# A change to a kernel

A Trainium2 kernel in Tile for eight cores. Each change is traced through the code before it is run; then its result is given, and at the end why.

## The inputs

From the reference program:

~~~python
D_MODEL = 2048
BATCH = 1
SEQ = 256
DEPTH = 1
GDN_HEADS = 8
GDN_HEAD_DIM = 128
GDN_WIDTH = GDN_HEADS * GDN_HEAD_DIM
CONV_WIDTH = 4
GDN_CHUNK = 64
MOBA_HEADS = 8
MOBA_HEAD_DIM = 128
MOBA_WIDTH = MOBA_HEADS * MOBA_HEAD_DIM
MOBA_BLOCK = 256
MOBA_TOPK = 3
MOBA_QCHUNK = 128
NORM_EPS = 1e-6
NEG_INF = -1e30
SPLITS = (3 * GDN_WIDTH, GDN_WIDTH, GDN_HEADS, GDN_HEADS, 3 * MOBA_WIDTH, MOBA_WIDTH, D_MODEL, D_MODEL)
IN_WIDTH = 3 * GDN_WIDTH + GDN_WIDTH + 2 * GDN_HEADS + 3 * MOBA_WIDTH + MOBA_WIDTH + 2 * D_MODEL
kernel_name = "hybrid_gdn_moba_gated_merge"
_drawn_inputs = setup_float32
def setup_float32(seed: int = 0) -> dict:
    key = jax.random.key(0)
    ks = jax.random.split(key, 12)
    f32 = jnp.float32
    x = jax.random.normal(ks[0], (BATCH, SEQ, D_MODEL), f32)
    pre_norm_w = 1.0 + 0.05 * jax.random.normal(ks[1], (DEPTH, D_MODEL), f32)
    w_in = jax.random.normal(ks[2], (DEPTH, D_MODEL, IN_WIDTH), f32) * (D_MODEL ** -0.5)
    conv_w = jax.random.normal(ks[3], (DEPTH, CONV_WIDTH, 3 * GDN_WIDTH), f32) * (CONV_WIDTH ** -0.5)
    a_log = jnp.log(jax.random.uniform(ks[4], (DEPTH, GDN_HEADS), f32, minval=1.0, maxval=16.0))
    dt = jnp.exp(jax.random.uniform(ks[5], (DEPTH, GDN_HEADS), f32, minval=np.log(1e-3), maxval=np.log(1e-1)))
    dt_bias = dt + jnp.log(-jnp.expm1(-dt))
    gdn_norm_w = 1.0 + 0.05 * jax.random.normal(ks[6], (DEPTH, GDN_HEAD_DIM), f32)
    w_branch_a = jax.random.normal(ks[7], (DEPTH, GDN_WIDTH, D_MODEL), f32) * (GDN_WIDTH ** -0.5)
    w_branch_b = jax.random.normal(ks[8], (DEPTH, MOBA_WIDTH, D_MODEL), f32) * (MOBA_WIDTH ** -0.5)
    w_out = jax.random.normal(ks[9], (DEPTH, D_MODEL, D_MODEL), f32) * (D_MODEL ** -0.5)
    post_norm_w = 1.0 + 0.05 * jax.random.normal(ks[10], (DEPTH, D_MODEL), f32)
    return {"x": x, "pre_norm_w": pre_norm_w, "w_in": w_in, "conv_w": conv_w, "a_log": a_log,
            "dt_bias": dt_bias, "gdn_norm_w": gdn_norm_w, "w_branch_a": w_branch_a,
            "w_branch_b": w_branch_b, "w_out": w_out, "post_norm_w": post_norm_w}
def setup_float32(seed=0):
    import zlib
    import numpy as np
    out = dict(_drawn_inputs(seed))
    spreads = {}
    factors = {}
    for name, (base, spread) in spreads.items():
        noise = np.random.default_rng([zlib.crc32(name.encode()), seed]).standard_normal(out[name].shape)
        drawn = base * np.exp(spread * noise) if base else spread * noise
        out[name] = __import__('jax').numpy.asarray(drawn.astype(out[name].dtype))
    for name, factor in factors.items():
        out[name] = (out[name] * factor).astype(out[name].dtype)
    return out
def setup_inputs():
    return {k: jnp.asarray(v).astype(jnp.bfloat16) for k, v in setup_float32(0).items()}
~~~

## The kernel

This version passes the check below.

~~~python
from concourse import mybir
import concourse.bass as bass
from concourse.libnrt import (
    TRN2_NUM_CORES_PER_NODE as NODE,
    PhysicalAddress,
    get_dma_mask_from_physical,
    logical_to_physical_core_id,
)
from concourse.kernels.custom_comms.operand import DstId, remote_transfer
ALU = mybir.AluOpType
ACTF = mybir.ActivationFunctionType
AX = mybir.AxisListType
BF = mybir.dt.bfloat16
F32 = mybir.dt.float32
F16 = mybir.dt.float16
SYNC = mybir.DependencyInfo(mybir.DependencyClass.Sync, mybir.DependencyReason.DATA)
NEG = -1e30
EPS = 1e-6
MESH = ("core_a", "core_b", "hbm")
def input_shard_spec():
    return {
        "w_branch_a": (None, None, MESH),
        "w_branch_b": (None, None, MESH),
        "w_out": (None, None, MESH),
        "post_norm_w": (None, MESH),
        "a_log": (None, MESH),
        "dt_bias": (None, MESH),
    }
def pair_plan(node_id_4):
    phys = [logical_to_physical_core_id(lg, node_id_4, trn_type="TRN2") for lg in range(NODE)]
    out = {}
    for lg, ps in enumerate(phys):
        taken, writes = 0, []
        for pd in phys[lg - lg % 2:lg - lg % 2 + 2]:
            free = get_dma_mask_from_physical(ps, pd) & ~taken
            mine = [e for e in range(16) if free >> e & 1][:8]
            assert len(mine) == 8
            m = sum(1 << e for e in mine)
            taken |= m
            writes.append((pd, m))
        out[ps] = (lg % 2, writes)
    return out
def root_plan(node_id_4):
    phys = [logical_to_physical_core_id(lg, node_id_4, trn_type="TRN2") for lg in range(NODE)]
    out = {}
    for lg, ps in enumerate(phys):
        pd = phys[lg - lg % 8]
        free = get_dma_mask_from_physical(ps, pd)
        mine = [e for e in range(16) if free >> e & 1][:8]
        assert len(mine) == 8
        out[ps] = (lg % 8, pd, sum(1 << e for e in mine))
    return out
def kernel(tc, ins, outs):
    nc = tc.nc
    x = ins["x"][0]
    w_in = ins["w_in"][0].rearrange("(k p) c -> p k c", p=128)
    groups = [list(range(8))]
    pairs = [pair_plan(i) for i in range(2)]
    roots = [root_plan(i) for i in range(2)]
    n_arms = NODE if pairs[0] == pairs[1] and roots[0] == roots[1] else 4 * NODE
    with tc.sbuf_pool(name="sb", bufs=1) as sb, tc.psum_pool(name="ps", bufs=1) as ps, tc.manual_schedule():
        mixer(tc, nc, ins, outs, x, w_in, groups, pairs, roots, n_arms, sb, ps)
def mixer(tc, nc, ins, outs, x, w_in, groups, pairs, roots, n_arms, sb, ps):
    def T(shape, dt, name, **kw):
        return sb.tile(shape, dt, name=name, **kw)
    BUFS = {"tr": 1, "pj": 3, "g": 4}
    def P(shape, tag, name, dt=F32):
        return ps.tile(shape, dt, name=name, tag=tag, bufs=BUFS[tag])
    flying = []
    def load(out, in_, depth=3, eng=nc.sync):
        d = eng.dma_start(out=out, in_=in_)
        if len(flying) >= depth:
            e = flying[-depth]
            tc.add_manual_dep(d.ins, e.ins.name, SYNC, reason="DMA turn")
        flying.append(d)
        return d
    nc.scalar.preload_act_table_set("natural_log_exp_and_others")
    prow = T([16, 128], BF, "prow")
    nc.scalar.dma_start(out=prow[:], in_=ins["pre_norm_w"][0].rearrange("(k p) -> k p", p=128))
    xt = T([128, 2, 2048], BF, "xt")
    xr = x.rearrange("(t p) d -> p t d", p=128)
    def load_x(c, eng):
        load(xt[:, :, c * 512:(c + 1) * 512], xr[:, :, c * 512:(c + 1) * 512], 8, eng)
    load_x(0, nc.sync)
    load_x(1, nc.sync)
    load_x(2, nc.sync)
    load_x(3, nc.sync)
    pid = nc.sync.partition_id()
    par = pid % 2
    pc0 = (pid // 2) * 256
    W = {}
    def load_w(name, col, parts, depth=3):
        if name not in W:
            W[name] = T([128, 16, 256], BF, name)
        for q in parts:
            load(W[name][:, 4 * q:4 * q + 4, :], w_in[:, 4 * q:4 * q + 4, bass.ds(col, 256)], depth)
    load_w("w1", pc0 + 1024 + par * 1024, range(4), 8)
    wba = T([128, 16, 16], BF, "wba")
    load(wba[:], w_in[:, :, 4096:4112], 8)
    sc2 = T([1, 2], BF, "sc2")
    nc.sync.dma_start(out=sc2[:, 0:1], in_=ins["a_log"][:, :])
    nc.sync.dma_start(out=sc2[:, 1:2], in_=ins["dt_bias"][:, :])
    load_w("w2", pc0 + par * 3072, range(4), 5)
    load_w("w3", pc0 + 4112 + par * 1024, range(4))
    load_w("w4", pc0 + 4112 + 2048 + par * 1024, range(4))
    load_w("wga", pid * 256 + 8208, range(4))
    wa = T([128, 8, 256], BF, "wa")
    war = ins["w_branch_a"][0].rearrange("(h p) c -> p h c", p=128)
    wb = T([128, 8, 256], BF, "wb")
    wbr = ins["w_branch_b"][0].rearrange("(h p) c -> p h c", p=128)
    load_w("wgb", pid * 256 + 8208 + 2048, range(4))
    for h in range(2):
        load(wa[:, 4 * h:4 * h + 4, :], war[:, 4 * h:4 * h + 4, :])
    for h in range(2):
        load(wb[:, 4 * h:4 * h + 4, :], wbr[:, 4 * h:4 * h + 4, :])
    wo = T([128, 16, 256], BF, "wo")
    wor = ins["w_out"][0].rearrange("(h p) c -> p h c", p=128)
    for h in range(4):
        load(wo[:, h * 4:(h + 1) * 4, :], wor[:, h * 4:(h + 1) * 4, :])
    pnw = T([128, 256], BF, "pnw")
    load(pnw[:], ins["post_norm_w"][:, :].to_broadcast([128, 256]))
    ones_b = T([128, 128], BF, "ones_b")
    nc.gpsimd.memset(ones_b[:], 1.0)
    identb = T([128, 128], BF, "identb")
    nc.gpsimd.affine_select(out=identb[:], in_=ones_b[:], pattern=[[-1, 128]], compare_op=ALU.is_equal,
                            fill=0.0, base=0, channel_multiplier=1)
    ones_f = T([128, 128], F32, "ones_f")
    nc.vector.memset(ones_f[:], 1.0)
    zb = T([128, 128], BF, "zb")
    nc.vector.memset(zb[:], 0.0)
    half_p = T([128, 2], F32, "half_p")
    nc.vector.memset(half_p[:], 0.5)
    half_n = T([128, 2], F32, "half_n")
    nc.vector.memset(half_n[:], -0.5)
    eps2 = T([128, 2], F32, "eps2")
    nc.vector.memset(eps2[:], EPS)
    rows = T([16, 128], BF, "rows")
    nc.vector.memset(rows[:], 0.0)
    rec = [T([128, 2, 260], BF, f"rec{i}") for i in range(4)]
    nc.vector.memset(rec[0][:, :, 0:4], 0.0)
    nc.vector.memset(rec[1][:, :, 0:4], 0.0)
    ev_a = T([128, 8, 256], BF, "ev_a")
    ev_b = T([128, 8, 256], BF, "ev_b")
    ev_m = T([128, 8, 256], BF, "ev_m")
    ev_n = [T([128, 8, 128], BF, f"ev_n{t}") for t in range(2)]
    ev_y = [T([128, 17, 65], F32, f"ev_y{c}") for c in range(2)]
    for e in ev_y:
        nc.vector.memset(e[:, 0:16, :], 0.0)
        nc.vector.memset(e[:, 16:17, :], 4 * EPS)
    pid_v = nc.vector.partition_id()
    warm = P([128, 128], "g", "warm")
    for i in range(19):
        nc.tensor.matmul(warm[:], lhsT=identb[:], rhs=identb[:], start=(i == 0), stop=(i == 18))
    pid_p = nc.gpsimd.partition_id()
    for s in (1, 2, 0):
        nc.gpsimd.dma_start(out=rows[4 * s:4 * s + 4, :],
                            in_=ins["conv_w"][0][:, bass.ds(pid_p * 128 + s * 1024, 128)])
    nc.gpsimd.dma_start(out=rows[12:13, :], in_=ins["gdn_norm_w"][:, :])
    cc_cm = tc.collective(replica_groups=groups, sems=13,
                          shared_outs=[r[:] for r in (*rec, ev_a, ev_b, ev_m, *ev_n, *ev_y)])
    cc = cc_cm.__enter__()
    tri_b = T([128, 128], BF, "tri_b")
    nc.gpsimd.affine_select(out=tri_b[:], in_=ones_b[:], pattern=[[1, 128]], compare_op=ALU.is_ge,
                            fill=0.0, base=0, channel_multiplier=-1)
    m_incl = T([128, 128], BF, "m_incl")
    nc.gpsimd.affine_select(out=m_incl[:], in_=zb[:], pattern=[[-1, 128]], compare_op=ALU.is_ge,
                            fill=NEG, base=0, channel_multiplier=1)
    tri_s = T([128, 128], F32, "tri_s")
    nc.gpsimd.affine_select(out=tri_s[:], in_=ones_f[:], pattern=[[1, 128]], compare_op=ALU.is_gt,
                            fill=0.0, base=0, channel_multiplier=-1)
    bd = T([128, 128], BF, "bd")
    bv = bd[:].rearrange("p (n b) -> p n b", b=16)
    nc.gpsimd.affine_select(out=bv, in_=ones_b[:].rearrange("p (n b) -> p n b", b=16), pattern=[[-16, 8], [0, 16]],
                            compare_op=ALU.is_ge, fill=0.0, base=0, channel_multiplier=1)
    nc.gpsimd.affine_select(out=bv, in_=bv, pattern=[[16, 8], [0, 16]],
                            compare_op=ALU.is_ge, fill=0.0, base=15, channel_multiplier=-1)
    bdc = T([128, 128], BF, "bdc")
    nc.gpsimd.tensor_tensor(bdc[:], ones_b[:], bd[:], ALU.subtract)
    identh = T([128, 128], F16, "identh")
    nc.gpsimd.tensor_copy(identh[:], identb[:])
    pcol = T([128, 16], F32, "pcol")
    ssx = T([128, 3, 2], F32, "ssx")
    junk = T([128, 1024], BF, "junk")
    hT = T([128, 16, 256], BF, "hT")
    def turn(c):
        pt = P([128, 4, 256], "g", f"pt{c}", BF)
        for k in range(4):
            for t in range(2):
                nc.tensor.transpose(pt[:, k, t * 128:(t + 1) * 128],
                                    xt[:, t, (4 * c + k) * 128:(4 * c + k + 1) * 128], identb[:])
        if c == 0:
            ps_r = P([128, 16], "pj", "ps_r", BF)
            nc.tensor.transpose(ps_r[:], prow[:], identb[0:16, 0:16])
            nc.vector.tensor_copy(pcol[:], ps_r[:])
        nc.vector.tensor_tensor(hT[:, 4 * c:4 * c + 4, :], pt[:],
                                pcol[:, 4 * c:4 * c + 4].unsqueeze(2).to_broadcast([128, 4, 256]), ALU.mult)
        if c != 2:
            c0 = min(c, 2)
            for t in range(2):
                nc.scalar.activation(junk[:, 0:(c + 1 - c0) * 512], xt[:, t, c0 * 512:(c + 1) * 512], ACTF.Square,
                                     scale=2048 ** -0.5, accum_out=ssx[:, c0, t:t + 1])
    first = {}
    def sec0(q):
        for j in range(2):
            if j not in first:
                first[j] = P([128, 256], "pj", f"pp0{j}")
            for k in range(4 * q, 4 * q + 4):
                nc.tensor.matmul(first[j][:], lhsT=W["w1"][:, k, j * 128:(j + 1) * 128], rhs=hT[:, k, :],
                                 start=(k == 0), stop=(k == 15))
    turn(0)
    turn(1)
    turn(2)
    turn(3)
    ms = T([128, 2], F32, "ms")
    ms0 = T([128, 2], F32, "ms0")
    nc.gpsimd.tensor_tensor(ms0[:], ssx[:, 0, :], eps2[:], ALU.add)
    ms1 = T([128, 2], F32, "ms1")
    nc.gpsimd.tensor_tensor(ms1[:], ssx[:, 1, :], ms0[:], ALU.add)
    rstd = T([128, 2], F32, "rstd")
    lnm = T([128, 2], F32, "lnm")
    for t in range(2):
        nc.scalar.activation(lnm[:, t:t + 1], ssx[:, 2, t:t + 1], ACTF.Ln, bias=ms1[:, t:t + 1])
    rhl = T([128, 2, 2], BF, "rhl")
    nc.scalar.activation(rhl[:, 0, :], lnm[:], ACTF.Exp, scale=-0.5)
    nc.scalar.activation(rstd[:], lnm[:], ACTF.Exp, scale=-0.5)
    nc.gpsimd.tensor_tensor(rhl[:, 1, :], rstd[:], rhl[:, 0, :], ALU.subtract)
    sec0(0)
    sec0(1)
    sec0(2)
    ps_c = P([128, 16], "g", "ps_c", BF)
    nc.tensor.transpose(ps_c[:], rows[:], identb[0:16, 0:16])
    ccol = T([128, 16], F32, "ccol")
    nc.vector.tensor_copy(ccol[:], ps_c[:])
    hw = T([128, 1], F32, "hw")
    nc.vector.tensor_scalar(hw[:], ccol[:, 12:13], 0.5, None, op0=ALU.mult)
    ps_rb = P([128, 256], "g", "ps_rb")
    for t in range(2):
        for i in range(2):
            nc.tensor.matmul(ps_rb[:, t * 128:(t + 1) * 128], lhsT=rhl[:, i, t:t + 1].to_broadcast([128, 128]),
                             rhs=identb[:], start=(i == 0), stop=(i == 1))
    rbc = T([128, 256], F32, "rbc")
    nc.scalar.copy(rbc[:], ps_rb[:])
    sec0(3)
    ps_s = P([128, 2], "g", "ps_s")
    nc.tensor.matmul(ps_s[:], lhsT=ones_b[0:1, :], rhs=sc2[:], start=True, stop=True)
    negA = T([128, 1], F32, "negA")
    nc.scalar.activation(negA[:], ps_s[:, 0:1], ACTF.Exp)
    sec = [T([128, 2, 256], BF, f"sec{i}") for i in range(4)]
    def swap(i):
        for arm in tc.SwitchCoreId([mybir.EngineType.Pool], n=n_arms):
            me, writes = pairs[arm.node_id_4 & 1][arm.pa.phys]
            tr = []
            for j, (dst, mask) in enumerate(writes):
                pa = PhysicalAddress.from_phys(dst)
                tr.append(remote_transfer(dst_ids=[DstId(rid=pa.rid, pnc=pa.pnc)], dma_engine_mask=mask,
                                          remote_sem=cc.sems[i].sem, src=sec[i][:, j, :],
                                          dst=rec[i][:, me, 4:260]))
            cc.remote_dma_fused(tr)
        cc.wait_inc(cc.sems[i], 16, acquire=[rec[i][:]])
    def gather(i, dst, src):
        inc = cc.remote_dma_broadcast_einops(dst[:], src[:], remote_sem=cc.sems[i], repeat="R p f -> S p R f")
        cc.wait_inc(cc.sems[i], inc, acquire=[dst[:]])
    for j in range(2):
        nc.vector.tensor_tensor(sec[0][:, j, :], first[j][:], rbc[:], ALU.mult)
    swap(0)
    tga = T([128, 2, 256], F32, "tga")
    tgb = T([128, 2, 256], F32, "tgb")
    def stream():
        pq = [P([128, 256], "pj", f"pp1{j}") for j in range(2)]
        for k in range(16):
            for j in range(2):
                nc.tensor.matmul(pq[j][:], lhsT=W["w2"][:, k, j * 128:(j + 1) * 128], rhs=hT[:, k, :],
                                 start=(k == 0), stop=(k == 15))
                if k == 15:
                    def out(j=j):
                        nc.vector.tensor_tensor(sec[1][:, j, :], pq[j][:], rbc[:], ALU.mult)
                        if j == 1:
                            swap(1)
                    held.append(out)
                yield 1
        for i, w in ((2, "w3"), (3, "w4")):
            for j in range(2):
                p = P([128, 256], "pj", f"pp{i}{j}")
                for k in range(16):
                    nc.tensor.matmul(p[:], lhsT=W[w][:, k, j * 128:(j + 1) * 128], rhs=hT[:, k, :],
                                     start=(k == 0), stop=(k == 15))
                    if k == 15:
                        nc.vector.tensor_tensor(sec[i][:, j, :], p[:], rbc[:], ALU.mult)
                        if j == 1:
                            swap(i)
                    yield 1
        for c in range(2):
            p = P([128, 256], "pj", f"pga{c}")
            for k in range(16):
                nc.tensor.matmul(p[:], lhsT=W["wga"][:, k, c * 128:(c + 1) * 128], rhs=hT[:, k, :],
                                 start=(k == 0), stop=(k == 15))
                if k == 15:
                    g = T([128, 256], F32, f"gga{c}")
                    nc.vector.tensor_tensor(g[:], p[:], rbc[:], ALU.mult)
                    nc.scalar.activation(tga[:, c, :], g[:], ACTF.Tanh, scale=0.5)
                yield 1
        for t, c in ((0, 0), (0, 1), (1, 0), (1, 1)):
            sl = slice(t * 128, (t + 1) * 128)
            if (t, c) != (0, 1):
                p = P([128, 2, 128], "pj", f"pgb{t}{c}")
            for k in range(16):
                nc.tensor.matmul(p[:, c, :], lhsT=W["wgb"][:, k, c * 128:(c + 1) * 128], rhs=hT[:, k, sl],
                                 start=(k == 0), stop=(k == 15))
                if k == 15 and (t, c) != (0, 0):
                    cs = slice(0, 2) if t == 0 else slice(c, c + 1)
                    n = cs.stop - cs.start
                    g = T([128, n, 128], F32, f"ggb{t}{c}")
                    nc.vector.tensor_tensor(g[:], p[:, cs, :], rbc[:, sl].unsqueeze(1).to_broadcast([128, n, 128]),
                                            ALU.mult)
                    nc.scalar.activation(tgb[:, cs, sl], g[:], ACTF.Tanh, scale=0.5)
                yield 0.5
    held = []
    left = stream()
    count = [0]
    def fill(n):
        goal = count[0] + n
        while count[0] < goal:
            done = next(left, 0)
            if not done:
                break
            count[0] += done
    def flush():
        while held:
            held.pop(0)()
    def fill_to(n):
        fill(n - count[0])
    def conv_pool(xp, s, name):
        r = None
        for j in range(4):
            m = T([128, 256], F32, f"cm{j}_{name}")
            nc.gpsimd.tensor_scalar(m[:], xp[:, 1 + j:257 + j], ccol[:, 4 * s + j:4 * s + j + 1], 1.0,
                                    op0=ALU.mult, op1=ALU.mult)
            if r is not None:
                a = T([128, 256], F32, f"ca{j}_{name}")
                nc.gpsimd.tensor_tensor(a[:], r[:], m[:], ALU.add)
                m = a
            r = m
        return r
    ps_ba = P([128, 2, 16], "g", "ps_ba")
    for t in range(2):
        for k in range(16):
            nc.tensor.matmul(ps_ba[:, t, :], lhsT=hT[:, k, t * 128:(t + 1) * 128], rhs=wba[:, k, :],
                             start=(k == 0), stop=(k == 15))
    dtb = T([128, 1], F32, "dtb")
    nc.vector.tensor_copy(dtb[:], ps_s[:, 1:2])
    ba = T([128, 2, 16], F32, "ba")
    for t in range(2):
        nc.vector.tensor_scalar(ba[:, t, :], ps_ba[:, t, :], rstd[:, t:t + 1], None, op0=ALU.mult)
    zg = T([128, 2], F32, "zg")
    nc.vector.tensor_scalar(zg[:], ba[:, :, bass.ds(pid_v + 8, 1)], dtb[:], None, op0=ALU.add)
    pcv = conv_pool(rec[0][:, 1, :], 2, "v")
    ck = [T([128, 256], F32, f"ck{j}") for j in range(4)]
    def tap(j):
        xp = rec[0][:, 0, 1 + j:257 + j]
        if j == 0:
            nc.vector.tensor_scalar(ck[0][:], xp, ccol[:, 4:5], None, op0=ALU.mult)
        else:
            nc.vector.scalar_tensor_tensor(ck[j][:], xp, ccol[:, 4 + j:5 + j], ck[j - 1][:], op0=ALU.mult, op1=ALU.add)
    tap(0)
    zz = T([128, 4], F32, "zz")
    nc.vector.scalar_tensor_tensor(zz[:, 0:2], zg[:], -1.0, zg[:], op0=ALU.mult, op1=ALU.min)
    nc.vector.tensor_scalar(zz[:, 2:4], ba[:, :, bass.ds(pid_v, 1)].rearrange("p a b -> p (a b)"), -1.0, None,
                            op0=ALU.mult)
    zexp = T([128, 4], F32, "zexp")
    nc.scalar.activation(zexp[:], zz[:], ACTF.Exp)
    zln = T([128, 4], F32, "zln")
    nc.scalar.activation(zln[:], zexp[:], ACTF.Ln, bias=1.0)
    for j in range(1, 4):
        tap(j)
    zsp = T([128, 2], F32, "zsp")
    nc.vector.scalar_tensor_tensor(zsp[:], zg[:], 0.0, zln[:, 0:2], op0=ALU.max, op1=ALU.add)
    gcol = T([128, 2], F32, "gcol")
    nc.vector.tensor_scalar(gcol[:], zsp[:], negA[:], -1.0, op0=ALU.mult, op1=ALU.mult)
    ghl = T([128, 2, 2], BF, "ghl")
    nc.vector.tensor_copy(ghl[:, 0, :], gcol[:])
    nc.vector.tensor_tensor(ghl[:, 1, :], gcol[:], ghl[:, 0, :], ALU.subtract)
    beta = T([128, 2], F32, "beta")
    def silu2(pc, name):
        th = T([128, 256], F32, f"th_{name}")
        nc.scalar.activation(th[:], pc[:], ACTF.Tanh, scale=0.5)
        o = T([128, 256], BF, f"cs_{name}")
        nc.vector.scalar_tensor_tensor(o[:], th[:], 1.0, pc[:], op0=ALU.add, op1=ALU.mult)
        return o
    ek = T([128, 256], F32, "ek")
    nc.scalar.activation(ek[:], ck[3][:], ACTF.Exp, scale=-1.0)
    lk = T([128, 256], F32, "lk")
    nc.scalar.activation(lk[:], ek[:], ACTF.Ln, bias=1.0)
    sk = T([128, 256], F32, "sk")
    nc.scalar.activation(sk[:], lk[:], ACTF.Exp, scale=-1.0)
    nc.scalar.activation(beta[:], zln[:, 2:4], ACTF.Exp, scale=-1.0)
    kT = T([128, 256], BF, "kT")
    nc.vector.tensor_tensor(kT[:], sk[:], ck[3][:], ALU.mult)
    sqk = T([128, 256], BF, "sqk")
    nc.scalar.activation(sqk[:], kT[:], ACTF.Square)
    fill(23)
    ps_gc = P([128, 2], "g", "ps_gc")
    for i in range(2):
        nc.tensor.matmul(ps_gc[:], lhsT=tri_b[:], rhs=ghl[:, i, :], start=(i == 0), stop=(i == 1))
    gc = T([128, 2], F32, "gc")
    nc.vector.tensor_copy(gc[:], ps_gc[:])
    pd = P([128, 2, 128], "g", "pd")
    for t in range(2):
        for i in range(2):
            nc.tensor.matmul(pd[:, t, :], lhsT=ghl[:, i, t:t + 1].to_broadcast([128, 128]), rhs=tri_b[:],
                             start=(i == 0), stop=(i == 1))
    dm = T([128, 2, 128], F32, "dm")
    for t in range(2):
        nc.vector.tensor_scalar(dm[:, t, :], pd[:, t, :], gc[:, t:t + 1], 0.0, op0=ALU.subtract, op1=ALU.min)
    de = T([128, 2, 128], F32, "de")
    nc.scalar.activation(de[:], dm[:], ACTF.Exp)
    eg1 = T([128, 1], F32, "eg1")
    nc.scalar.activation(eg1[:], gc[:, 1:2], ACTF.Exp)
    egb = T([128, 128], F32, "egb")
    nc.scalar.activation(egb[:], pd[:, 1, :], ACTF.Exp)
    nc.scalar.preload_act_table_set("exp_and_others")
    fill(8)
    ps_sk = P([128, 2], "g", "ps_sk")
    for t in range(2):
        nc.tensor.matmul(ps_sk[:, t:t + 1], lhsT=sqk[:, t * 128:(t + 1) * 128], rhs=ones_b[:, 0:1],
                         start=True, stop=True)
    ssk = T([128, 2], F32, "ssk")
    nc.vector.tensor_scalar(ssk[:], ps_sk[:], EPS, None, op0=ALU.add)
    rk2 = T([128, 2], F32, "rk2")
    nc.vector.reciprocal(rk2[:], ssk[:])
    cc_ = T([128, 2], F32, "cc_")
    nc.vector.tensor_tensor(cc_[:], rk2[:], beta[:], ALU.mult)
    dd = T([128, 2, 2, 128], F32, "dd")
    nc.vector.tensor_tensor(dd[:, :, 0, :], de[:], tri_s[:].unsqueeze(1).to_broadcast([128, 2, 128]), ALU.mult)
    nk = T([128, 2], F32, "nk")
    nc.gpsimd.tensor_tensor(nk[:], ssk[:], half_p[:], ALU.pow)
    LT = T([128, 2, 128], F16, "LT")
    pg = [P([128, 128], "g", f"pg{t}") for t in range(2)]
    for t in range(2):
        nc.tensor.matmul(pg[t][:], lhsT=kT[:, t * 128:(t + 1) * 128], rhs=kT[:, t * 128:(t + 1) * 128],
                         start=True, stop=True)
        nc.vector.scalar_tensor_tensor(LT[:, t, :], pg[t][:], cc_[:, t:t + 1], dd[:, t, 0, :],
                                       op0=ALU.mult, op1=ALU.mult)
    nc.gpsimd.tensor_tensor(dd[:, :, 1, :], de[:], tri_b[:].unsqueeze(1).to_broadcast([128, 2, 128]), ALU.mult)
    fill(7)
    def bc2(m):
        return m[:].unsqueeze(1).to_broadcast([128, 2, 128])
    pl = P([128, 2, 128], "tr", "pl", F16)
    for t in range(2):
        nc.tensor.transpose(pl[:, t, :], LT[:, t, :], identh[:])
        if t == 0:
            fill(1)
    p1T = T([128, 2, 128], F16, "p1T")
    nc.vector.tensor_tensor(p1T[:], LT[:], bc2(bd), ALU.mult)
    p1 = T([128, 2, 128], F16, "p1")
    nc.vector.tensor_tensor(p1[:], pl[:], bc2(bd), ALU.mult)
    flush()
    fill(4)
    tt0 = T([128, 2, 128], F16, "tt0")
    nN = T([128, 2, 128], F16, "nN")
    cur = [(p1[:, t, :], p1T[:, t, :]) for t in range(2)]
    tt = [tt0[:, t, :] for t in range(2)]
    rhs = [T([128, 128], BF, "rhs0"), T([128, 256], BF, "rhs1")]
    kd0 = T([128, 128], BF, "kd0")
    nkh = T([128, 2], F32, "nkh")
    def power(step):
        nxt = list(cur)
        if step < 3:
            n = 2 if step < 2 else 1
            for t in range(2):
                a, aT = cur[t]
                pp = P([128, 2, 128], "g", f"pw{step}{t}")
                nc.tensor.matmul(pp[:, 0, :], lhsT=aT, rhs=a, start=True, stop=True)
                if n == 2:
                    nc.tensor.matmul(pp[:, 1, :], lhsT=a, rhs=aT, start=True, stop=True)
                o = T([128, 2, 128], F16, f"po{step}{t}")
                nc.scalar.copy(o[:, 0:n, :], pp[:, 0:n, :])
                nxt[t] = (o[:, 0, :], o[:, 1, :])
        if step > 0:
            for t in range(2):
                pp = P([128, 128], "g", f"tw{step}{t}")
                nc.tensor.matmul(pp[:], lhsT=cur[t][0], rhs=tt[t], start=True, stop=True)
                o = T([128, 128], F16, f"to{step}{t}")
                nc.vector.tensor_tensor(o[:], pp[:], tt[t], ALU.add)
                tt[t] = o[:]
        cur[:] = nxt
    power(0)
    nc.vector.tensor_tensor(tt0[:], bc2(identh), p1T[:], ALU.subtract)
    nc.vector.tensor_tensor(nN[:], pl[:], bc2(bdc), ALU.mult)
    nc.vector.tensor_scalar(nkh[:], nk[:], 0.5, None, op0=ALU.mult)
    kcd = T([128, 1], F32, "kcd")
    nc.vector.tensor_tensor(kcd[:], de[:, 0, 127:128], cc_[:, 0:1], ALU.mult)
    pcq = conv_pool(rec[1][:, 0, :], 0, "q")
    th_v = T([128, 256], F32, "th_v")
    nc.scalar.activation(th_v[:], pcv[:], ACTF.Tanh, scale=0.5)
    fill(5)
    power(1)
    vT = T([128, 256], BF, "vT")
    nc.vector.scalar_tensor_tensor(vT[:], th_v[:], 1.0, pcv[:], op0=ALU.add, op1=ALU.mult)
    pk = P([128, 2, 128], "tr", "pk", BF)
    for t in range(2):
        nc.tensor.transpose(pk[:, t, :], kT[:, t * 128:(t + 1) * 128], identb[:])
    nc.scalar.activation(kd0[:], pk[:, 0, :], ACTF.Copy, scale=kcd[:])
    nc.scalar.activation(rhs[1][:, 128:256], pk[:, 1, :], ACTF.Copy, scale=eg1[:])
    fill(6)
    power(2)
    fill(4)
    pv = P([128, 2, 128], "tr", "pv", BF)
    for t in range(2):
        nc.tensor.transpose(pv[:, t, :], vT[:, t * 128:(t + 1) * 128], identb[:])
    for t in range(2):
        nc.scalar.activation(rhs[t][:, 0:128], pv[:, t, :], ACTF.Copy, scale=nkh[:, t:t + 1])
    fill(2)
    power(3)
    fill(7)
    xs, ys = [], []
    for t in range(2):
        px = P([128, 2, 128], "g", f"px{t}")
        nc.tensor.matmul(px[:, 0, :], lhsT=tt[t], rhs=nN[:, t, :], start=True, stop=True)
        nc.tensor.matmul(px[:, 1, :], lhsT=nN[:, t, :], rhs=tt[t], start=True, stop=True)
        xn = T([128, 2, 128], F16, f"xn{t}")
        nc.scalar.activation(xn[:], px[:], ACTF.Copy, scale=-1.0)
        xs.append(xn)
    for t in range(2):
        n = 128 * (t + 1)
        py0 = P([128, n], "g", f"py0{t}")
        nc.tensor.matmul(py0[:], lhsT=tt[t], rhs=rhs[t][:], start=True, stop=True)
        y0 = T([128, n], BF, f"y0{t}")
        nc.scalar.copy(y0[:], py0[:])
        ys.append(y0)
    def apply(name, t, mT, y):
        n = 128 * (t + 1)
        p = P([128, n], "g", f"pa_{name}{t}")
        nc.tensor.matmul(p[:], lhsT=mT, rhs=y[:], start=True, stop=True)
        if t == 0:
            fill(1)
        o = T([128, n], BF, f"{name}{t}")
        nc.vector.tensor_tensor(o[:], p[:], y[:], ALU.add)
        return o
    qT = silu2(pcq, "q")
    fill(4)
    x2 = []
    for t in range(2):
        xn = xs[t]
        p2 = P([128, 2, 128], "g", f"p2{t}")
        nc.tensor.matmul(p2[:, 0, :], lhsT=xn[:, 1, :], rhs=xn[:, 0, :], start=True, stop=True)
        nc.tensor.matmul(p2[:, 1, :], lhsT=xn[:, 0, :], rhs=xn[:, 1, :], start=True, stop=True)
        o = T([128, 2, 128], F16, f"x2{t}")
        nc.scalar.copy(o[:], p2[:])
        x2.append(o)
    ys = [apply("y1", t, xs[t][:, 1, :], ys[t]) for t in range(2)]
    sqq = T([128, 256], BF, "sqq")
    nc.scalar.activation(sqq[:], qT[:], ACTF.Square)
    fill(6)
    x4 = []
    for t in range(2):
        p4 = P([128, 128], "g", f"p4{t}")
        nc.tensor.matmul(p4[:], lhsT=x2[t][:, 0, :], rhs=x2[t][:, 1, :], start=True, stop=True)
        o = T([128, 128], F16, f"x4{t}")
        nc.scalar.copy(o[:], p4[:])
        x4.append(o)
    fill(4)
    ys = [apply("y2", t, x2[t][:, 1, :], ys[t]) for t in range(2)]
    qg1 = T([128, 128], F32, "qg1")
    nc.gpsimd.tensor_tensor(qg1[:], qT[:, 128:256], egb[:], ALU.mult)
    zc = rec[1][:, 1, 4:260]
    tz = T([128, 256], F32, "tz")
    nc.scalar.activation(tz[:], zc, ACTF.Tanh, scale=0.5)
    zw = T([128, 256], F32, "zw")
    nc.scalar.activation(zw[:], zc, ACTF.Copy, scale=hw[:])
    gzb = T([128, 256], BF, "gzb")
    nc.vector.scalar_tensor_tensor(gzb[:], tz[:], 1.0, zw[:], op0=ALU.add, op1=ALU.mult)
    ps_sq = P([128, 2], "tr", "ps_sq")
    for t in range(2):
        nc.tensor.matmul(ps_sq[:, t:t + 1], lhsT=sqq[:, t * 128:(t + 1) * 128], rhs=ones_b[:, 0:1],
                         start=True, stop=True)
    eq = T([128, 2], F32, "eq")
    nc.vector.tensor_scalar(eq[:], ps_sq[:], 4 * EPS, EPS * 128, op0=ALU.add, op1=ALU.mult)
    fill(6)
    us = []
    for t in range(2):
        n = 128 * (t + 1)
        p = P([128, n], "g", f"pa_u{t}")
        nc.tensor.matmul(p[:], lhsT=x4[t][:], rhs=ys[t][:], start=True, stop=True)
        o = T([128, n], BF, f"uu{t}")
        nc.vector.tensor_tensor(o[:], p[:], ys[t][:], ALU.add)
        us.append(o)
    u0, uw1 = us
    AT = T([128, 2, 128], BF, "AT")
    for t in range(2):
        pa = P([128, 128], "g", f"pa{t}")
        nc.tensor.matmul(pa[:], lhsT=kT[:, t * 128:(t + 1) * 128], rhs=qT[:, t * 128:(t + 1) * 128],
                         start=True, stop=True)
        nc.vector.scalar_tensor_tensor(AT[:, t, :], pa[:], cc_[:, t:t + 1], dd[:, t, 1, :],
                                       op0=ALU.mult, op1=ALU.mult)
    fill(8)
    pS = P([128, 128], "g", "pS")
    nc.tensor.matmul(pS[:], lhsT=kd0[:], rhs=u0[:], start=True, stop=True)
    S1 = T([128, 128], BF, "S1")
    nc.scalar.copy(S1[:], pS[:])
    ss_o = T([128, 2], F32, "ss_o")
    po = [P([128, 128], "g", f"po_{t}") for t in range(2)]
    nc.tensor.matmul(po[0][:], lhsT=AT[:, 0, :], rhs=u0[:], start=True, stop=True)
    nc.scalar.activation(junk[:, 0:128], po[0][:], ACTF.Square, accum_out=ss_o[:, 0:1])
    fill(2)
    pm = P([128, 128], "g", "pm")
    nc.tensor.matmul(pm[:], lhsT=uw1[:, 128:256], rhs=AT[:, 1, :], start=True, stop=True)
    pT1 = T([128, 128], BF, "pT1")
    nc.vector.tensor_tensor(pT1[:], qg1[:], pm[:], ALU.subtract)
    fill(7)
    nc.tensor.matmul(po[1][:], lhsT=AT[:, 1, :], rhs=uw1[:, 0:128], start=True, stop=False)
    nc.tensor.matmul(po[1][:], lhsT=pT1[:], rhs=S1[:], start=False, stop=True)
    nc.scalar.activation(junk[:, 0:128], po[1][:], ACTF.Square, accum_out=ss_o[:, 1:2])
    mo_ = T([128, 2], F32, "mo_")
    nc.vector.scalar_tensor_tensor(mo_[:], ss_o[:], 1.0 / 128, eq[:], op0=ALU.mult, op1=ALU.add)
    ro = T([128, 2], F32, "ro")
    nc.gpsimd.tensor_tensor(ro[:], mo_[:], half_n[:], ALU.pow)
    mq = rec[2][:, 0, 4:260]
    mk = rec[2][:, 1, 4:260]
    scale = 128 ** -0.5
    pqs = []
    for t in range(2):
        n = 128 * (t + 1)
        pq = P([128, n], "g", f"pq{t}")
        for c in range(t + 1):
            nc.tensor.matmul(pq[:, c * 128:(c + 1) * 128], lhsT=mq[:, t * 128:(t + 1) * 128],
                             rhs=mk[:, c * 128:(c + 1) * 128], start=True, stop=(c < t))
        nc.tensor.matmul(pq[:, t * 128:n], lhsT=identb[:], rhs=m_incl[:], start=False, stop=True)
        pqs.append(pq)
    pr = []
    for t in range(2):
        n = 128 * (t + 1)
        pq = pqs[t]
        mx = T([128, 1], F32, f"mx{t}")
        nc.vector.reduce_max(mx[:], pq[:], axis=AX.X)
        nmx = T([128, 1], F32, f"nmx{t}")
        nc.vector.tensor_scalar(nmx[:], mx[:], -scale, None, op0=ALU.mult)
        pe = T([128, n], F32, f"pe{t}")
        sm = T([128, 1], F32, f"sm{t}")
        nc.scalar.activation(pe[:], pq[:], ACTF.Exp, bias=nmx[:], scale=scale, accum_out=sm[:])
        pr.append((pe, sm))
    mz = rec[3][:, 1, 4:260]
    tmz = T([128, 256], F32, "tmz")
    nc.scalar.activation(tmz[:], mz, ACTF.Tanh, scale=0.5)
    oa = T([128, 2, 128], BF, "oa")
    for t in range(2):
        nc.vector.tensor_scalar(oa[:, t, :], po[t][:], ro[:, t:t + 1], None, op0=ALU.mult)
    pbs = []
    for t in range(2):
        pe, sm = pr[t]
        rs = T([128, 1], F32, f"rs{t}")
        nc.vector.reciprocal(rs[:], sm[:])
        pb = T([128, 128 * (t + 1)], BF, f"pb{t}")
        pbs.append((pb, pe, rs))
    nc.vector.tensor_scalar(pbs[0][0][:], pbs[0][1][:], pbs[0][2][:], None, op0=ALU.mult)
    fill(15)
    pmv = P([128, 2, 128], "g", "pmv", BF)
    for t in range(2):
        nc.tensor.transpose(pmv[:, t, :], rec[3][:, 0, 4 + t * 128:132 + t * 128], identb[:])
    poT = P([128, 256], "tr", "poT", BF)
    for t in range(2):
        nc.tensor.transpose(poT[:, t * 128:(t + 1) * 128], oa[:, t, :], identb[:])
    oaT = T([128, 256], BF, "oaT")
    nc.vector.tensor_tensor(oaT[:], poT[:], gzb[:], ALU.mult)
    gather(5, ev_a, oaT)
    nc.vector.tensor_scalar(pbs[1][0][:], pbs[1][1][:], pbs[1][2][:], None, op0=ALU.mult)
    pbs = [p[0] for p in pbs]
    tmz2 = T([128, 256], F32, "tmz2")
    nc.vector.tensor_scalar(tmz2[:], tmz[:], 0.5, 0.5, op0=ALU.mult, op1=ALU.add)
    sz = T([128, 256], F32, "sz")
    nc.gpsimd.tensor_tensor(sz[:], tmz2[:], mz, ALU.mult)
    mv = T([128, 2, 128], BF, "mv")
    nc.scalar.copy(mv[:], pmv[:])
    fill(6)
    ppt = P([128, 3, 128], "tr", "ppt", BF)
    nc.tensor.transpose(ppt[:, 0, :], pbs[0][:], identb[:])
    nc.tensor.transpose(ppt[:, 1, :], pbs[1][:, 0:128], identb[:])
    nc.tensor.transpose(ppt[:, 2, :], pbs[1][:, 128:256], identb[:])
    pts = T([128, 3, 128], BF, "pts")
    nc.scalar.copy(pts[:], ppt[:])
    fill(9)
    pob = P([128, 256], "g", "pob")
    nc.tensor.matmul(pob[:, 0:128], lhsT=mv[:, 0, :], rhs=pts[:, 0, :], start=True, stop=True)
    nc.tensor.matmul(pob[:, 128:256], lhsT=mv[:, 0, :], rhs=pts[:, 1, :], start=True, stop=False)
    nc.tensor.matmul(pob[:, 128:256], lhsT=mv[:, 1, :], rhs=pts[:, 2, :], start=False, stop=True)
    obT = T([128, 256], BF, "obT")
    nc.vector.tensor_tensor(obT[:], pob[:], sz[:], ALU.mult)
    gather(4, ev_b, obT)
    fill_to(144)
    fa = T([128, 2, 256], F32, "fa")
    def branch_a(t):
        sl = slice(t * 128, (t + 1) * 128)
        pa_ = P([128, 2, 128], "g", f"pua{t}")
        for c in range(2):
            for h in range(8):
                nc.tensor.matmul(pa_[:, c, :], lhsT=wa[:, h, c * 128:(c + 1) * 128], rhs=ev_a[:, h, sl],
                                 start=(h == 0), stop=(h == 7))
        nc.vector.scalar_tensor_tensor(fa[:, :, sl], tga[:, :, sl], 1.0, pa_[:], op0=ALU.add, op1=ALU.mult)
    def merge(slot, dst, t, cs):
        sl = slice(t * 128, (t + 1) * 128)
        n = cs.stop - cs.start
        pb_ = P([128, n, 128], "g", f"pub{slot}")
        for c in range(n):
            for h in range(8):
                nc.tensor.matmul(pb_[:, c, :], lhsT=wb[:, h, (cs.start + c) * 128:(cs.start + c + 1) * 128],
                                 rhs=ev_b[:, h, sl], start=(h == 0), stop=(h == 7))
        f = T([128, n, 128], F32, f"fb{slot}")
        nc.vector.scalar_tensor_tensor(f[:], tgb[:, cs, sl], 1.0, pb_[:], op0=ALU.add, op1=ALU.mult)
        mT = T([128, n * 128], BF, f"mT{slot}")
        nc.vector.tensor_tensor(mT[:].rearrange("p (c i) -> p c i", c=n), fa[:, cs, sl], f[:], ALU.add)
        gather(slot, dst, mT)
    branch_a(0)
    merge(6, ev_m, 0, slice(0, 2))
    branch_a(1)
    fill_to(152)
    merge(7, ev_n[0], 1, slice(0, 1))
    fill_to(160)
    merge(10, ev_n[1], 1, slice(1, 2))
    nc.scalar.preload_act_table_set("sqrt_and_others")
    yb = [T([128, 2, 65], F32, f"yb{t}") for t in range(2)]
    def out_mm(p, t, c, cols):
        for r in range(8):
            m = ev_m[:, r, c * 128:(c + 1) * 128] if t == 0 else ev_n[c][:, r, :]
            nc.tensor.matmul(p[:], lhsT=m, rhs=wo[:, 2 * r + c, cols],
                             start=(c == 0 and r == 0), stop=(c == 1 and r == 7))
    def out_part(p, t, h):
        nc.scalar.activation(junk[:, h * 128:(h + 1) * 128], p[:], ACTF.Square, scale=2048 ** -0.5,
                             accum_out=yb[t][:, h, 64:65])
        nc.vector.tensor_tensor(yb[t][:, h, 0:64].bitcast(BF), p[:], pnw[:, h * 128:(h + 1) * 128], ALU.mult)
    def send(t):
        for arm in tc.SwitchCoreId([mybir.EngineType.Pool], n=n_arms):
            me, dst, mask = roots[arm.node_id_4 & 1][arm.pa.phys]
            pa = PhysicalAddress.from_phys(dst)
            for h in range(2):
                sem = cc.sems[(8, 9, 11, 12)[2 * t + h]]
                cc.remote_dma_fused([remote_transfer(
                    dst_ids=[DstId(rid=pa.rid, pnc=pa.pnc)], dma_engine_mask=mask, remote_sem=sem.sem,
                    src=yb[t][:, h:h + 1, :], dst=ev_y[t][:, 2 * me + h:2 * me + h + 1, :])])
                if me == 0:
                    cc.wait_inc(sem, 64, acquire=[ev_y[t][:]])
    def sum_y(t):
        sy = T([128, 1], F32, f"sy{t}")
        nc.vector.tensor_reduce(sy[:], ev_y[t][:, :, 64:65].rearrange("p a b -> p (a b)"),
                                axis=AX.X, op=ALU.add)
        return sy
    for t in range(2):
        for h in range(2):
            p = P([128, 128], "g", f"py{t}{h}")
            for c in range(2):
                out_mm(p, t, c, slice(h * 128, (h + 1) * 128))
            if (t, h) == (1, 1):
                sy0 = sum_y(0)
            out_part(p, t, h)
        send(t)
    out_r = outs[0][0].rearrange("(t p) d -> p t d", p=128)
    pf = {}
    PE_COLS = {(0, 2): 512, (0, 3): 512, (1, 2): 512, (1, 3): 256}
    for t in range(2):
        for c in (2, 3):
            pf[t, c] = P([128, 512], "pj" if (t, c) == (1, 3) else "g" if c == 2 or t == 1 else "tr", f"pf{t}{c}")
            n = PE_COLS[t, c]
            nc.tensor.matmul(pf[t, c][:, 0:n], lhsT=identb[:], rhs=xt[:, t, c * 512:c * 512 + n],
                             start=True, stop=False)
    ry = [T([128, 1], F32, f"ry{t}") for t in range(2)]
    dgy = [T([128, 128], BF, f"dgy{t}") for t in range(2)]
    ot = [T([128, 2048], BF, f"ot{t}") for t in range(2)]
    def root_y(t, sy):
        qy = T([128, 1], F32, f"qy{t}")
        nc.scalar.activation(qy[:], sy[:], ACTF.Sqrt)
        nc.vector.reciprocal(ry[t][:], qy[:])
        nc.vector.tensor_scalar(dgy[t][:], identb[:], ry[t][:], None, op0=ALU.mult)
    def split(ap):
        return ap.rearrange("p (a b) -> p a b", b=128)
    def y_of(t, c0, n):
        return ev_y[t][:, c0 // 128:(c0 + n) // 128, 0:64].bitcast(BF)
    def by_dve(t, c0, n):
        nc.vector.scalar_tensor_tensor(split(ot[t][:, c0:c0 + n]), y_of(t, c0, n), ry[t][:],
                                       split(xt[:, t, c0:c0 + n]), op0=ALU.mult, op1=ALU.add)
    def by_pool(t, c0, n):
        tmp = T([128, n], F32, f"tmp{t}{c0}")
        nc.gpsimd.tensor_scalar(split(tmp[:]), y_of(t, c0, n), ry[t][:], 1.0, op0=ALU.mult, op1=ALU.mult)
        nc.gpsimd.tensor_tensor(ot[t][:, c0:c0 + n], tmp[:], xt[:, t, c0:c0 + n], ALU.add)
    def pe_part(t, c):
        n = PE_COLS[t, c]
        nc.tensor.matmul(split(pf[t, c][:, 0:n]), lhsT=dgy[t][:], rhs=y_of(t, c * 512, n), start=False, stop=True)
    def act_part(t, c):
        n = PE_COLS[t, c]
        nc.scalar.copy(ot[t][:, c * 512:c * 512 + n], pf[t, c][:, 0:n])
    def store(t, c, n=1, eng=nc.sync):
        eng.dma_start(out=out_r[:, t, c * 512:(c + n) * 512], in_=ot[t][:, c * 512:(c + n) * 512])
    root_y(0, sy0)
    pe_part(0, 2)
    pe_part(0, 3)
    by_dve(0, 0, 512)
    by_pool(0, 768, 256)
    store(0, 0)
    by_dve(0, 512, 256)
    act_part(0, 2)
    store(0, 1)
    store(0, 2)
    sy1 = sum_y(1)
    root_y(1, sy1)
    act_part(0, 3)
    store(0, 3)
    by_pool(1, 1792, 256)
    pe_part(1, 2)
    pe_part(1, 3)
    by_dve(1, 0, 512)
    act_part(1, 2)
    store(1, 0)
    store(1, 2)
    act_part(1, 3)
    by_dve(1, 512, 512)
    store(1, 1)
    store(1, 3)
    cc_cm.__exit__(None, None, None)
~~~

## The check

Each version is built for the chip and then run in the instruction-level simulator with its race detector on. The run must end, and the outputs must be finite and agree with the reference within bounds. A version can fail by a data race, a semaphore race, a deadlock, NaN or inf, wrong values, a read of memory that it has not written, or a refusal by the build. The simulator fills memory that was never written with NaN and refuses most reads of bytes that still belong to an earlier tile. Tile gives a tile its slot at its first write; tiles of one tag take their slots in the order in which the code first writes them, while other ready work may be reordered; a deadlock over slots is found when the kernel is built.

## Change 1, to the kernel above

~~~diff
--- before.py
+++ after.py
@@ -370,10 +370,12 @@
     nc.scalar.activation(zexp[:], zz[:], ACTF.Exp)
     zln = T([128, 4], F32, "zln")
     nc.scalar.activation(zln[:], zexp[:], ACTF.Ln, bias=1.0)
-    for j in range(1, 4):
-        tap(j)
+    nc.scalar.preload_act_table_set("exp_and_others")
+    tap(1)
+    tap(2)
     zsp = T([128, 2], F32, "zsp")
     nc.vector.scalar_tensor_tensor(zsp[:], zg[:], 0.0, zln[:, 0:2], op0=ALU.max, op1=ALU.add)
+    tap(3)
     gcol = T([128, 2], F32, "gcol")
     nc.vector.tensor_scalar(gcol[:], zsp[:], negA[:], -1.0, op0=ALU.mult, op1=ALU.mult)
     ghl = T([128, 2, 2], BF, "ghl")
@@ -386,15 +388,8 @@
         o = T([128, 256], BF, f"cs_{name}")
         nc.vector.scalar_tensor_tensor(o[:], th[:], 1.0, pc[:], op0=ALU.add, op1=ALU.mult)
         return o
-    ek = T([128, 256], F32, "ek")
-    nc.scalar.activation(ek[:], ck[3][:], ACTF.Exp, scale=-1.0)
-    lk = T([128, 256], F32, "lk")
-    nc.scalar.activation(lk[:], ek[:], ACTF.Ln, bias=1.0)
-    sk = T([128, 256], F32, "sk")
-    nc.scalar.activation(sk[:], lk[:], ACTF.Exp, scale=-1.0)
+    kT = silu2(ck[3], "k")
     nc.scalar.activation(beta[:], zln[:, 2:4], ACTF.Exp, scale=-1.0)
-    kT = T([128, 256], BF, "kT")
-    nc.vector.tensor_tensor(kT[:], sk[:], ck[3][:], ALU.mult)
     sqk = T([128, 256], BF, "sqk")
     nc.scalar.activation(sqk[:], kT[:], ACTF.Square)
     fill(23)
@@ -417,14 +412,13 @@
     nc.scalar.activation(eg1[:], gc[:, 1:2], ACTF.Exp)
     egb = T([128, 128], F32, "egb")
     nc.scalar.activation(egb[:], pd[:, 1, :], ACTF.Exp)
-    nc.scalar.preload_act_table_set("exp_and_others")
-    fill(8)
+    fill(5)
     ps_sk = P([128, 2], "g", "ps_sk")
     for t in range(2):
         nc.tensor.matmul(ps_sk[:, t:t + 1], lhsT=sqk[:, t * 128:(t + 1) * 128], rhs=ones_b[:, 0:1],
                          start=True, stop=True)
     ssk = T([128, 2], F32, "ssk")
-    nc.vector.tensor_scalar(ssk[:], ps_sk[:], EPS, None, op0=ALU.add)
+    nc.vector.tensor_scalar(ssk[:], ps_sk[:], 4 * EPS, None, op0=ALU.add)
     rk2 = T([128, 2], F32, "rk2")
     nc.vector.reciprocal(rk2[:], ssk[:])
     cc_ = T([128, 2], F32, "cc_")
@@ -501,7 +495,7 @@
         nc.tensor.transpose(pk[:, t, :], kT[:, t * 128:(t + 1) * 128], identb[:])
     nc.scalar.activation(kd0[:], pk[:, 0, :], ACTF.Copy, scale=kcd[:])
     nc.scalar.activation(rhs[1][:, 128:256], pk[:, 1, :], ACTF.Copy, scale=eg1[:])
-    fill(6)
+    fill(4)
     power(2)
     fill(4)
     pv = P([128, 2, 128], "tr", "pv", BF)
@@ -511,7 +505,7 @@
         nc.scalar.activation(rhs[t][:, 0:128], pv[:, t, :], ACTF.Copy, scale=nkh[:, t:t + 1])
     fill(2)
     power(3)
-    fill(7)
+    fill(4)
     xs, ys = [], []
     for t in range(2):
         px = P([128, 2, 128], "g", f"px{t}")
@@ -575,7 +569,7 @@
                          start=True, stop=True)
     eq = T([128, 2], F32, "eq")
     nc.vector.tensor_scalar(eq[:], ps_sq[:], 4 * EPS, EPS * 128, op0=ALU.add, op1=ALU.mult)
-    fill(6)
+    fill(4)
     us = []
     for t in range(2):
         n = 128 * (t + 1)
@@ -592,7 +586,7 @@
                          start=True, stop=True)
         nc.vector.scalar_tensor_tensor(AT[:, t, :], pa[:], cc_[:, t:t + 1], dd[:, t, 1, :],
                                        op0=ALU.mult, op1=ALU.mult)
-    fill(8)
+    fill(6)
     pS = P([128, 128], "g", "pS")
     nc.tensor.matmul(pS[:], lhsT=kd0[:], rhs=u0[:], start=True, stop=True)
     S1 = T([128, 128], BF, "S1")
@@ -606,7 +600,7 @@
     nc.tensor.matmul(pm[:], lhsT=uw1[:, 128:256], rhs=AT[:, 1, :], start=True, stop=True)
     pT1 = T([128, 128], BF, "pT1")
     nc.vector.tensor_tensor(pT1[:], qg1[:], pm[:], ALU.subtract)
-    fill(7)
+    fill(5)
     nc.tensor.matmul(po[1][:], lhsT=AT[:, 1, :], rhs=uw1[:, 0:128], start=True, stop=False)
     nc.tensor.matmul(po[1][:], lhsT=pT1[:], rhs=S1[:], start=False, stop=True)
     nc.scalar.activation(junk[:, 0:128], po[1][:], ACTF.Square, accum_out=ss_o[:, 1:2])
@@ -677,7 +671,7 @@
     nc.tensor.transpose(ppt[:, 2, :], pbs[1][:, 128:256], identb[:])
     pts = T([128, 3, 128], BF, "pts")
     nc.scalar.copy(pts[:], ppt[:])
-    fill(9)
+    fill(6)
     pob = P([128, 256], "g", "pob")
     nc.tensor.matmul(pob[:, 0:128], lhsT=mv[:, 0, :], rhs=pts[:, 0, :], start=True, stop=True)
     nc.tensor.matmul(pob[:, 128:256], lhsT=mv[:, 0, :], rhs=pts[:, 1, :], start=True, stop=False)
~~~

### Trace

1. The diff, hunk by hunk.
   - Hunk 1: `preload_act_table_set("exp_and_others")` moves up to just after `zln`. The taps are split so that `tap(3)` follows `zsp`.
   - Hunk 2: `ek`, `lk`, `sk` and the old `kT` go; `kT = silu2(ck[3], "k")` makes tiles `th_k` and `cs_k`.
   - Hunk 3: the later preload goes; `fill(8)` becomes `fill(5)`; `ssk` adds `4 * EPS`.
   - Hunks 4 to 9: `fill` 6→4, 7→4, 6→4, 8→6, 7→5 and 9→6. These move matmuls of `stream()` (tag `pj`, 3 slots) and, with them, the points where `swap(i)` is written.

2. Table sets: does any function run after the early preload without being in `exp_and_others`? The removed `lk` was the only `Ln` after `zln`. What remains is `Exp`, `Tanh`, `Square`, `Copy`, and `Sqrt` after its own preload. The Trainium skill's page "ScalarE: Activation LUTs" places tanh and exp in `exp_and_others` and says that cheap functions are in every set. This closes.

3. Engine order around the taps. ScalarE runs `zexp`, `zln`, preload, `th_k`, `beta`, `sqk`. VectorE runs `tap(0)`, `zz`, `tap(1)`, `tap(2)`, `zsp`, `tap(3)`, `gcol`, `ghl`, `cs_k`. `zexp` needs `zz`, `zsp` needs `zln`, `th_k` needs `ck[3]`, `cs_k` needs `th_k`, and `sqk` needs `cs_k`. Every edge leads forward, so there is no cycle. `silu2` is defined above its new call, and the names `th_k` and `cs_k` collide with none printed. The operands are [128, 256] tiles in SBUF, as for the `q` call. VectorE's `scalar_tensor_tensor` there has two SBUF inputs that both start at partition 0.

4. Scale: `silu2` gives `(tanh(x/2)+1)*x`, which is twice silu, so `kT` doubles. Do the consumers cancel it?
   - `sqk` sums are 4 times the old, `ssk = 4(ss+EPS)`, so `rk2` and `cc_` are a quarter.
   - `LT` is `pg * cc_`: 4 × 1/4 = 1.
   - `nk = ssk ** 0.5` doubles, so `rhs[t][:, 0:128]`, and with it `u0` and the first half of `uw1`, double.
   - `kd0` takes `kcd = de * cc_`: 2 × 1/4 = 1/2, and `pS = kd0.T @ u0` is 1/2 × 2 = 1.
   - `rhs[1][:, 128:256]` doubles; `AT` is 2 × 1/4 = 1/2; `pm` is 2 × 1/2 = 1.
   - `po[0]` is 1/2 × 2 = 1, and `po[1]` likewise, its `pT1 @ S1` part being unchanged.
   
   The arithmetic is consistent, `EPS` included.

5. The stream's milestones, by units yielded. `w2` takes 16 × 2 = 32 units; its two `out` closures are held at units 31 and 32, and `swap(1)` lies inside the second. `w3` takes units 33 to 64, with `swap(2)` written at unit 64. `w4` takes units 65 to 96, with `swap(3)` written at unit 96 under `if j == 1: swap(i)`. `wga` takes 97 to 128 and `wgb` 129 to 160.

6. Is `flush()` still after unit 32? The fills before it are 23 + 5 + 7 + 1 = 36 (formerly 39). Both closures are in `held`, and `pcq = conv_pool(rec[1][:, 0, :], 0, "q")` is written after `flush()`. Slots: `pp10` and `pp11` are held, `pp20` (from unit 33) has the third slot, and `pp21` starts only at unit 49. No slot cycle arises.

7. Running total after the flush, new values:
   - `fill(4)` 40, `fill(5)` 45, `fill(4)` 49 after `pk`, `fill(4)` 53 after `power(2)`, `fill(2)` 55, `fill(4)` 59 after `power(3)`.
   - `fill(4)` after `qT` 63; `apply("y1", ...)` at t=0, `fill(1)` 64; `fill(6)` 70; `fill(4)` 74; `apply("y2", ...)` 75.
   - `fill(4)` after `eq` 79; `fill(6)` after `AT` 85; `fill(2)` 87; `fill(5)` after `pT1` 92.
   
   The former total at this point was 39 + 4 + 5 + 6 + 4 + 2 + 7 + 4 + 1 + 6 + 4 + 1 + 6 + 8 + 2 + 7 = 106.

8. `mq = rec[2][:, 0, 4:260]` and `mk` are read by the `pq` matmuls at total 92. `swap(2)` was written at unit 64, so its `wait_inc(..., acquire=[rec[2][:]])` comes before them. `zc = rec[1][:, 1, 4:260]` also comes after `swap(1)`. Those two close.

9. `mz = rec[3][:, 1, 4:260]` is read by `nc.scalar.activation(tmz[:], mz, ACTF.Tanh, scale=0.5)`. No `fill` stands between the one ending at 92 and this line; the next is `fill(15)`, after `pbs`. Who has written `rec[3]` by then? The memsets cover only `rec[0][:, :, 0:4]` and `rec[1][:, :, 0:4]`. The sole writer of columns 4:260 of `rec[3]` is `swap(3)`, at unit 96. With 92 units issued, `j == 1` of `w4` has reached k = 11; units 93 to 96 (k = 12 to 15) come only inside `fill(15)`. So the read is written before both the send and the `wait_inc` that acquires `rec[3]`. Formerly 106 exceeded 96.

10. Can dependency tracking still save the read? The tracking follows the order of the code: a read before the write gives no wait on that later write, only an edge the other way. The context is `tc.manual_schedule()`, so nothing printed moves the activation behind the later `swap(3)`. ScalarE can run the `Tanh` once the `pe` exponentials are done. The exchange, by contrast, still needs four matmuls, a VectorE multiply and a DMA with a fixed cost near 2 µs by the Trainium skill's "DMA: Bandwidth & Descriptors". The bytes are therefore still unwritten at the read. A peer's write into `rec[3]` is also unordered with this read, so a race is possible too, but the unwritten read comes first.

11. Consequences and remaining places. If the read were let through, `tmz` would carry NaN through `tmz2`, `sz` and `obT` into the result. The later `sz` and `pmv` reads of `rec[3]`: `pmv` follows `fill(15)` (total 107) and `sz` follows it too, so both come after `swap(3)`. After that, 107 + 6 + 6 = 119, and `fill_to(144)`, `fill_to(152)` and `fill_to(160)` absorb the rest. `tga` is complete at unit 128, before `branch_a`, and `tgb` for t = 0 at 144, before `merge(6, ...)`.

12. Weighing: the rescaling and table move hold, but the reduced fills put `tmz` four units ahead of `swap(3)`. That is certain from code order. How it is named depends on the checker: an unwritten read is met first, with the race with the peer's write or the resulting NaN as alternatives. The forecast is a failure by reading `rec[3]` before anything has written it.

Verdict before the run: it reads memory that it has not written, or goes out of bounds (chance of passing: 4 in 100).

### Result

The version read memory that it had not written, or went out of bounds.

~~~text
concourse.bass_interp.WorkerFailure: Worker process crashed during simulation: 3 (exit code 1), 5 (exit code 1), 8 (exit code 1)
Worker 3 raised RuntimeError: Attempt to read data for sbuf tensor rec3_179 (id: 31) accessed memory that's uninitialized
(The other workers' errors are in this exception's `raised`, and on stderr.)
~~~

## Trying a fix

Step 9 found it: the uninitialized `rec3_179` that worker 3 reports is `rec[3]`, read as `mz` at unit 92, before `swap(3)` at 96. The `Tanh` must follow that swap; placing it after `fill(15)`, at 107, keeps every reduced fill. No other printed `rec` read precedes its swap.

~~~diff
--- before.py
+++ after.py
@@ -635,5 +635,4 @@
     mz = rec[3][:, 1, 4:260]
     tmz = T([128, 256], F32, "tmz")
-    nc.scalar.activation(tmz[:], mz, ACTF.Tanh, scale=0.5)
     oa = T([128, 2, 128], BF, "oa")
     for t in range(2):
@@ -648,4 +647,5 @@
     nc.vector.tensor_scalar(pbs[0][0][:], pbs[0][1][:], pbs[0][2][:], None, op0=ALU.mult)
     fill(15)
+    nc.scalar.activation(tmz[:], mz, ACTF.Tanh, scale=0.5)
     pmv = P([128, 2, 128], "g", "pmv", BF)
     for t in range(2):
~~~

At 107 units `swap(3)` and its acquire are written, so the `Tanh` waits for both halves of `rec[3]`. `tmz2` and `sz` still follow it. The send needs nothing from this activation: its `sec[3]` multiply precedes it in code, so no engine cycle arises. The remaining risk is a second fault hidden by the crash, such as wrong values from the doubled `kT`; the scale factors cancel through `cc_`, `kcd` and `nk`, so a pass is likely. Chance of passing: 92 in 100.

The patched version passed the check.

The run confirms that the later `Tanh` removes the unwritten read; the patched version was not run on a chip. The patch cures the fault and adds no wait beyond the one for the arrival. No printed ScalarE instruction lies between the old and new places, so that engine's order is unchanged. No part of the change is given up, and the code shows no other place to mend. The table move and the rescaling passed together, so neither is proven alone.

## Why change 1 failed

`cc.wait_inc` executes nothing by default: it makes this core's later accesses of the `acquire=` buffers wait. A read written ahead of it therefore gets no wait for the arrival. This rule comes from the tools' source.

Before the change, the larger fills put `swap(3)` ahead of the read, and nothing else protected it.

A chip would be harmed too: with no wait on the arrival, the Tanh would take whatever SBUF held, and `sz` and `obT` would be wrong (not run).

The trace in hindsight. The forecast was right. Step 9 decided it, resting on the totals of step 7, and both hold.

The patched version's pass leaves the table move, the `4 * EPS` scaling and the pool slots without a complaint from the check. The message did not show the race that step 10 raised as possible; in the patched version the read waits for the arrival.

To carry over. When filler counts that drive a generator are cut, add them up again at each read of a buffer whose send and `wait_inc` are issued by that generator. An acquire protects only accesses written after it.
